# A change to a kernel

A Trainium2 kernel in Tile. Each change is traced through the code before it is run; then its result is given, and at the end why.

## The inputs

From the reference program:

~~~python
D_MODEL = 1024
BATCH = 1
SEQ = 1024
DEPTH = 1
DEC_BATCH = 1
DEC_SEQ = 32
PAST_LEN = 512
CHUNK = 64
N_META = 16
N_HEADS = 8
QK_NOPE = 128
QK_ROPE = 64
V_DIM = 128
QK_DIM = QK_NOPE + QK_ROPE
Q_LORA = 384
KV_LORA = 256
D_SSM = D_MODEL
SSM_GROUP = 16
N_GROUPS = D_SSM // SSM_GROUP
SSM_STATE = 64
D_FF = 4 * D_MODEL
Q_BLOCK = 128
ROPE_THETA = 10000.0
EPS = 1e-6
ATTN_SCALE = QK_DIM ** -0.5
NEG_INF = -1e30
O_KV = Q_LORA
O_KR = O_KV + KV_LORA
O_SSM = O_KR + QK_ROPE
O_GA = O_SSM + D_SSM
O_GB = O_GA + D_MODEL
IN_COLS = O_GB + D_MODEL
kernel_name = "mla_s5_gated_streaming_encoder_step"
~~~

The reference program's inputs, by name, type and shape:

~~~text
x_prompt: float32 [1, 1024, 1024]
x_sample: float32 [1, 32, 1024]
cache_latent: float32 [1, 1, 512, 256]
cache_krope: float32 [1, 1, 512, 64]
cache_meta_latent: float32 [1, 1, 16, 256]
cache_meta_krope: float32 [1, 1, 16, 64]
state_ssm_re: float32 [1, 1, 64, 64]
state_ssm_im: float32 [1, 1, 64, 64]
meta_tokens: float32 [16, 1024]
norm_mix: float32 [1, 1024]
w_in: float32 [1, 1024, 3776]
q_lora_norm: float32 [1, 384]
w_uq: float32 [1, 384, 8, 192]
q_nope_norm: float32 [1, 128]
q_rope_norm: float32 [1, 64]
kv_lora_norm: float32 [1, 256]
k_rope_norm: float32 [1, 64]
w_ukv: float32 [1, 256, 8, 256]
k_nope_norm: float32 [1, 128]
w_o_attn: float32 [1, 8, 128, 1024]
ssm_a_re: float32 [1, 64, 64]
ssm_a_im: float32 [1, 64, 64]
ssm_log_dt: float32 [1, 64]
ssm_b_re: float32 [1, 64, 64, 16]
ssm_b_im: float32 [1, 64, 64, 16]
ssm_c_re: float32 [1, 64, 16, 64]
ssm_c_im: float32 [1, 64, 16, 64]
ssm_d: float32 [1, 1024]
w_glu_v: float32 [1, 1024, 1024]
w_glu_g: float32 [1, 1024, 1024]
w_out: float32 [1, 1024, 1024]
norm_mlp: float32 [1, 1024]
w_mlp_up: float32 [1, 1024, 4096]
w_mlp_down: float32 [1, 4096, 1024]
~~~

## The kernel

This version passes the check below. Parts that the changes do not touch are left out, as marked.

~~~python
from contextlib import ExitStack
import math
import numpy as np
import concourse.bass as bass
import concourse.tile as tile
from concourse import mybir
from concourse._compat import with_exitstack
F32 = mybir.dt.float32
F32R = mybir.dt.float32r
BF16 = mybir.dt.bfloat16
I32 = mybir.dt.int32
AF = mybir.ActivationFunctionType
ALU = mybir.AluOpType
AX = mybir.AxisListType
PSUM = bass.MemoryType.PSUM
DRAM = bass.MemoryType.DRAM
D = 1024
SEQ = 1024
NM = 16
DS = 32
PAST = 512
H = 8
QL = 384
KL = 256
NQ = 704
T = 8
KC = 134
NT = T * KC
KQ = 132
NQT = T * KQ
CH = [(0, 358), (358, 358), (716, 356)]
CQ = [(0, 352), (352, 352), (704, 352)]
KEYS = 1616
K_EX = 1040
K_CA = 1104
NORM = ("vector","vector","vector")
G3 = [(0, 3), (3, 3), (6, 2)]
GQ = [(t0 * KQ, nt * KQ) for t0, nt in G3]
EPS = 1e-6
SCALE = 192 ** -0.5
NEG = -1e30
GELU_C = math.sqrt(2.0 / math.pi)
TWO_PI_HI = 6.28125
TWO_PI_LO = 2.0 * math.pi - 6.28125
ROUND = 12582912.0
# ... lines 46 to 61 left out
    ident = np.eye(128, dtype=np.float32)
# ... lines 63 to 68 left out
def tile_layer(ctx: ExitStack, tc: tile.TileContext, a: dict, o: list, dbg=None):
    nc = tc.nc
    dbg = dbg or {}
    cst = ctx.enter_context(tc.tile_pool(name="cst", bufs=1))
    wp = ctx.enter_context(tc.tile_pool(name="wp", bufs=2))
    dr = ctx.enter_context(tc.tile_pool(name="dr", bufs=1, space=DRAM))
    ident = cst.tile([128, 128], F32, name="ident")
    nc.sync.dma_start(ident, a["c_ident"])
    def dscr(name, n, shape=(128, NQT)):
        return [dr.tile(list(shape), F32, name=f"{name}{i}") for i in range(n)]
# ... lines 79 to 83 left out
    def put(name, idx, src):
        if name in dbg:
            nc.sync.dma_start(dbg[name][idx], src)
    def split(hi, lo, src, hi_eng, lo_eng):
        if hi_eng is nc.scalar:
            nc.scalar.activation(hi, src, AF.Copy)
        else:
            hi_eng.tensor_copy(hi, src)
        lo_eng.tensor_tensor(lo, src, hi.bitcast(F32), ALU.subtract)
# ... lines 93 to 96 left out
    class Weights:
        def __init__(self, units):
            self.units, self.raw, self.hl, self.n = units, {}, {}, 0
        def load(self, i):
            if i >= len(self.units) or i in self.raw or i in self.hl:
                return
            src, kt, m = self.units[i]
            raw = wp.tile([128, 1152], F32, tag="raw", name="raw", bufs=2)
            nc.sync.dma_start(
                raw[:, :kt * m].rearrange("p (k m) -> p k m", k=kt), src.rearrange("(k p) m -> p k m", p=128)
            )
            self.raw[i] = raw
        def split(self, i):
            if i >= len(self.units) or i in self.hl:
                return
            self.load(i)
            src, kt, m = self.units[i]
            n = kt * m
            raw = self.raw.pop(i)
            wh = wp.tile([128, 1152], F32R, tag="wh", name="wh")
            wl = wp.tile([128, 1152], F32R, tag="wl", name="wl")
            split(wh[:, :n], wl[:, :n], raw[:, :n], nc.scalar, nc.gpsimd)
            v = lambda t: t[:, :n].rearrange("p (k m) -> p k m", k=kt)
            self.hl[i] = (v(wh), v(wl))
        def get(self, split_ahead=True):
            i = self.n
            self.n += 1
            self.split(i)
            if split_ahead:
                self.load(i + 1)
                self.split(i + 1)
            self.load(i + 1)
            self.load(i + 2)
            return self.hl.pop(i)
    def col(w, m, M=128):
        return w[:, m * 128:m * 128 + M]
# ... lines 133 to 138 left out
        w0, M = (m * 128, 128 if m < 5 else 64) if kind == "z" else (NQ + 1024 * "uab".index(kind) + m * 128, 128)
# ... lines 140 to 144 left out
    NG, GK = 8, 4
# ... lines 146 to 149 left out
    for q in range(NG):
        if q + 1 < NG:
            units += ups(q + 1, [0])
        units += [(col(flat("w_mlp_down")[q * 512:(q + 1) * 512], m), GK, 128) for m in range(8)]
        if q + 1 < NG:
            units += ups(q + 1, range(1, GK))
    ws = Weights(units)
    def lin(pool, tag, wh, wl, xh, xl, kt, M=128, chunks=CQ):
        ps = [pool.tile([128, 512], F32, tag=tag, name=tag) for _ in chunks]
        for k in range(kt):
            for p, (w, x) in enumerate(((wh, xh), (wh, xl), (wl, xh))):
                for (c0, n), pt in zip(chunks, ps):
                    nc.tensor.matmul(
                        pt[:M, :n], lhsT=w[:, k, :], rhs=x(k, c0, n),
                        start=(k == 0 and p == 0), stop=(k == kt - 1 and p == 2),
                    )
        return [(c0, n, pt[:M, :n]) for (c0, n), pt in zip(chunks, ps)]
    def rsqrt(pool, v, shape, tag, cap=None):
        R, n = shape
        y, hv, t = (pool.tile([128, cap or n], F32, tag=tag + x, name=tag + x)[:R, :n] for x in "yht")
        e = nc.vector
        e.tensor_scalar(y.bitcast(I32), v.bitcast(I32), -0.5, float(0x5f3759df), op0=ALU.mult, op1=ALU.add)
        e.tensor_scalar(hv, v, -0.5, None, op0=ALU.mult)
        for _ in range(3):
            e.tensor_tensor(t, y, y, ALU.mult)
            e.tensor_tensor(t, t, hv, ALU.mult)
            e.scalar_tensor_tensor(y, t, 1.5, y, op0=ALU.add, op1=ALU.mult)
        return y
    def bcast(ap, n):
        return bass.AP(tensor=ap.tensor, offset=ap.offset, ap=[[0, n]] + [list(x) for x in ap.ap[1:]])
    x_p = a["x_prompt"].rearrange("o (k t) d -> t (o k) d", t=T)
    x_s = a["x_sample"].rearrange("o l d -> (o l) d")
    xes, ges = ExitStack(), ExitStack()
    xnp = xes.enter_context(tc.tile_pool(name="xn", bufs=1, side="right"))
    gps = ges.enter_context(tc.tile_pool(name="gps", bufs=5, space=PSUM))
    with tc.tile_pool(name="s5", bufs=1) as sp, tc.tile_pool(name="sps", bufs=3, space=PSUM) as sps:
        xh = xnp.tile([128, 8, NT], F32R, name="xh")
        xl = xnp.tile([128, 8, NT], F32R, name="xl")
        xfull = [lambda k, c0, n, x=x: x[:, k, c0:c0 + n] for x in (xh, xl)]
        xout = [lambda k, c0, n, x=x: x[:, k].rearrange("p (t c) -> p t c", t=T)[:, c0 // KQ:(c0 + n) // KQ, 0:KQ]
                for x in (xh, xl)]
        def finish(kind, m, M, outs, st):
            for c0, n, ps in outs:
                if kind in "ab":
                    nc.scalar.activation(st[:M, c0:c0 + n], ps, AF.Tanh, scale=0.5)
                else:
                    nc.scalar.activation(st[:M, c0:c0 + n], ps, AF.Copy)
        dst_d = {"u": u_d, "a": ta_d, "b": tb_d, "z": z_d}
        stage = [lambda: sp.tile([128, NT], F32, tag="gst", name="gst", bufs=2)]
        def run_unit(kind, m):
            wh, wl = ws.get()
            M = 64 if (kind, m) == ("z", 5) else 128
            st = stage[0]()
            if kind == "u" or (kind == "z" and m > 2):
                finish(kind, m, M, lin(gps, "acc", wh, wl, *xfull, 8, M, CH), st)
                nc.sync.dma_start(dst_d[kind][m][:M], st[:M])
            else:
                finish(kind, m, M, lin(gps, "acc", wh, wl, *xout, 8, M, GQ), st)
                nc.sync.dma_start(dst_d[kind][m][:, :NQT], st[:, :NQT])
        warm = sp.tile([128, 1], F32, name="warm")
        nc.vector.memset(warm, 0.0)
        nc.scalar.activation(warm, warm, AF.Square)
        gbc = sp.tile([128, D], F32, tag="Gs", name="gbc")
        nc.scalar.dma_start(gbc, bcast(a["norm_mix"], 128))
        X = {}
        spare = iter([("M", 2)] * 2 + [("U", 2)] * 2 + [("Y", 3)] * 3 + [("A", 1), ("Bt", 1)])
        def load_x(t):
            tag, bufs = next(spare)
            X[t] = sp.tile([128, D], F32, tag=tag, name="X", bufs=bufs)[:128 if t < 8 else 48]
            if t < 8:
                nc.sync.dma_start(X[t], x_p[t])
            else:
                nc.sync.dma_start(X[t][0:32], x_s)
                nc.sync.dma_start(X[t][32:48], a["meta_tokens"])
        groups = [(8, 0), (1, 2), (3, 4), (5, 6, 7)]
        for ts in groups:
            for t in ts:
                load_x(t)
            if ts[0] in (1, 3):
                ws.load(ts[0] // 2)
            n = len(ts)
            ss = sp.tile([128, 3], F32, tag="ss", name="ss", bufs=2)[:, :n]
            if ts[0] == 8:
                nc.vector.memset(ss, 1.0)
            for e, t in enumerate(ts):
                sq = sp.tile([128, D], F32, tag="clm", name="sq", bufs=2)
# ... lines 236 to 239 left out
            for e, t in enumerate(ts):
                R = X[t].shape[0]
# ... lines 242 to 246 left out
                if t < 8:
                    for q in range(2):
                        pt = sps.tile([128, 4, 128], F32, tag="sp", name="sp")
# ... lines 250 to 253 left out
                else:
                    pt = sps.tile([128, 8, 6, 8], F32, tag="sp", name="sp")
# ... lines 256 to 269 left out
        with ExitStack() as _:
            del w_units[:2]
            run_unit(*w_units.pop(0))
            def cmul(eng, outr, outi, ar, ai, br, bi, t1, t2, neg=False):
                eng.tensor_tensor(t1, ar, br, ALU.mult)
                eng.tensor_tensor(t2, ai, bi, ALU.mult)
                eng.tensor_tensor(outr, t1, t2, ALU.subtract)
                eng.tensor_tensor(t1, ar, bi, ALU.mult)
                eng.tensor_tensor(t2, ai, br, ALU.mult)
                if neg:
                    nc.vector.scalar_tensor_tensor(outi, t1, -1.0, t2, op0=ALU.mult, op1=ALU.subtract)
                else:
                    eng.tensor_tensor(outi, t1, t2, ALU.add)
            V = nc.vector
            ld = sp.tile([32, 5, 128], F32, name="ld")
# ... lines 285 to 288 left out
            ldt = sp.tile([32, 2, 1], F32, name="ldt")
            nc.sync.dma_start(ldt[:, :, 0], a["ssm_log_dt"].rearrange("o (gp g2) -> (o gp) g2", g2=2))
            V.tensor_copy(ld[:, 4].rearrange("p (a b) -> p a b", a=2), ldt.to_broadcast([32, 2, 64]))
            pp = sps.tile([128, 512], F32, tag="sp", name="sp")
            for q in range(5):
                nc.tensor.transpose(pp[:, 32 * q:32 * q + 32], ld[:, q], ident[:32, :32])
            prm = sp.tile([128, 5, 32], F32, name="prm")
            V.tensor_copy(prm, pp[:, :160].rearrange("p (a b) -> p a b", a=5))
            ar, ai, str_, sti = prm[:, 0], prm[:, 1], prm[:, 2], prm[:, 3]
            tmp = sp.tile([128, 12, 32], F32, name="tmp")
# ... lines 299 to 314 left out
            pw = sp.tile([128, 2, 9, 32], F32, name="pw")
            pc = sp.tile([128, 2, 4, 32], F32, name="pc")
# ... lines 317 to 320 left out
            P = lambda q: (pw[:, 0, q], pw[:, 1, q])
# ... lines 322 to 341 left out
            mg8 = sp.tile([128, 32, 1], F32, name="mg8")
# ... lines 343 to 345 left out
            ek = sp.tile([128, 2, 8, 32], F32, name="ek")
# ... lines 347 to 355 left out
            bb = sp.tile([128, 2, 32, 16], F32, tag="W", name="bb")
            for q, nme in enumerate(("ssm_b_re", "ssm_b_im")):
                nc.sync.dma_start(bb[:, q], a[nme].rearrange("o (gp g2) n c -> (o g2 n) gp c", g2=2))
            bt = sp.tile([128, 2, 32, 16], F32, tag="wxt", name="bt")
            fb = lambda x: x[:, :, None].to_broadcast([128, 32, 16])
            bbar = sp.tile([128, 2, 32, 16], F32, name="bbar")
            cmul(V, bbar[:, 0], bbar[:, 1], fb(fr), fb(fi), bb[:, 0], bb[:, 1], bt[:, 0], bt[:, 1])
            bd = sp.tile([128, 2, 4, 2, 16], F32, name="bd")
            V.memset(bd, 0.0)
            ctr = sp.tile([128, 2, 32, 16], F32, name="ctr")
            for q, nme in enumerate(("ssm_c_re", "ssm_c_im")):
                cl = sp.tile([128, 4, 2, 64], F32, tag="clt", name="cl")
# ... lines 368 to 371 left out
                pp = sps.tile([128, 512], F32, tag="sp", name="sp")
# ... lines 373 to 377 left out
            m16 = sp.tile([128, 16], F32, name="m16")
            nc.sync.dma_start(m16, a["c_m16"])
            dd = sp.tile([128, 8], F32, name="dd")
            ddr = sp.tile([8, 128], F32, name="ddr")
            nc.sync.dma_start(ddr, a["ssm_d"].rearrange("o (j p) -> (o j) p", p=128))
            pp = sps.tile([128, 512], F32, tag="sp", name="sp")
            nc.tensor.transpose(pp[:, 0:8], ddr, ident[:8, :8])
            V.tensor_copy(dd, pp[:, 0:8])
            ext = sp.tile([128, 15, 16], F32, name="ext")
            V.memset(ext[:, 0:7], 0.0)
            xs = sp.tile([128, 2, 4, 136], F32, name="xs")
            V.memset(xs[:, :, :, 0:1], 0.0)
            fin = sp.tile([128, 2, 32, 2], F32, name="fin")
            hold = {}
            def st0(j):
                gs = slice(4 * j, 4 * j + 4)
                U = sp.tile([128, 8, KC], F32, tag="U", name="U", bufs=2)
                for g in range(8):
                    nc.sync.dma_start(U[:, g], u_d[j][16 * g:16 * g + 16].rearrange("c (s k) -> s c k", s=T))
                tb = sp.tile([128, 2, 4, 136], F32, tag="tb", name="tb")
                tt = sp.tile([128, 2, 4, 64], F32, tag="tt", name="tt")
                G = nc.gpsimd
# ... lines 400 to 408 left out
                cl = sp.tile([128, 2, 4, 9, 16], F32, tag="clm", name="clm", bufs=2)
                ct = sp.tile([128, 2, 4, 9, 16], F32, tag="clt", name="clt")
                wx = sp.tile([128, 2, 4, 8, 16], F32, tag="wxt", name="wxt")
# ... lines 412 to 421 left out
            def st1(j):
                cl, wx = hold[j]["cl"], hold[j]["wx"]
                W = sp.tile([128, 2, 4, 128], F32, tag="W", name="W")
                for q in range(2):
                    pp = sps.tile([128, 4, 128], F32, tag="sp", name="sp")
# ... lines 427 to 433 left out
                pk = sps.tile([128, 512], F32, tag="sp", name="sp")
# ... lines 435 to 445 left out
                M = sp.tile([128, 8, 128], F32, tag="M", name="M", bufs=2)
# ... lines 447 to 450 left out
            def st2(j):
                gs = slice(4 * j, 4 * j + 4)
                U, tb, W = hold[j]["U"], hold[j]["tb"], hold[j]["W"]
                G = nc.gpsimd
                for g in range(4):
                    px = sps.tile([128, 512], F32, tag="sp", name="sp")
# ... lines 457 to 470 left out
                A = sp.tile([128, 2, 4, 136], F32, tag="A", name="A")
                Bt = sp.tile([128, 2, 4, 136], F32, tag="Bt", name="Bt")
                cosb = fl(tb)[:, 0:1].to_broadcast([128, 2, 544])
                sinb = fl(tb)[:, 1:2].to_broadcast([128, 2, 544])
                L = sp.tile([128, 4, 136], F32, tag="L", name="L")
# ... lines 476 to 482 left out
                Gs = sp.tile([128, 2, 4, 136], F32, tag="Gs", name="Gs")
# ... lines 484 to 488 left out
                hb = sp.tile([128, 2, 4, KQ], F32, tag="hb", name="hb")
# ... lines 490 to 496 left out
            def st3(j):
                hj = hold.pop(j)
                U, M, cl, hb = hj["U"], hj["M"], hj["cl"], hj["hb"]
                Y = sp.tile([128, 8, KQ], F32, tag="Y", name="Y", bufs=3)
                for gs in ((0, 2, 4), (1, 3, 5), (6,), (7,)):
                    py = sps.tile([128, 512], F32, tag="sp", name="sp")
# ... lines 503 to 516 left out
                yt = sp.tile([128, NQT], F32, tag="Y", name="yt", bufs=3)
                nc.sync.dma_start(yt, y_d[j])
                hold[j] = dict(yt=yt)
            def st4(j):
                yt = hold[j]["yt"]
                w = sp.tile([128, NQT], F32, tag="Y", name="gw", bufs=3)
                nc.scalar.activation(w, yt, AF.Square)
                V.tensor_scalar(w, w, GELU_C * 0.044715, GELU_C, op0=ALU.mult, op1=ALU.add)
                nc.gpsimd.tensor_tensor(w, w, yt, ALU.mult)
                hold[j]["w"] = w
            def st5(j):
                yt, w = hold[j]["yt"], hold[j]["w"]
                nc.scalar.activation(w, w, AF.Tanh)
                V.scalar_tensor_tensor(w, w, 1.0, yt, op0=ALU.add, op1=ALU.mult)
                nc.sync.dma_start(s_d[j], w)
                put("y", j, yt)
                put("s", j, w)
# ... lines 534 to 543 left out
            pp = sps.tile([128, 512], F32, tag="sp", name="sp")
# ... lines 545 to 547 left out
            fo = sp.tile([32, 4, 128], F32, name="fo")
# ... lines 549 to 554 left out
    with tc.tile_pool(name="gl", bufs=1) as gl, tc.tile_pool(name="prp", bufs=3, space=PSUM) as prp:
        sh = gl.tile([128, 8, NQT], F32R, name="sh")
        sl = gl.tile([128, 8, NQT], F32R, name="sl")
        def gst():
            return gl.tile([128, NT], F32, tag="st", name="st", bufs=3)
# ... lines 560 to 570 left out
        kr_es = ctx.enter_context(tc.tile_pool(name="kr", bufs=1, side="right"))
        es = ExitStack()
        atc = es.enter_context(tc.tile_pool(name="atc", bufs=1, side="right"))
        cqh = atc.tile([128, 3, NQT], F32R, name="cqh")
        cql = atc.tile([128, 3, NQT], F32R, name="cql")
        ckh = atc.tile([128, 2, 1600], F32R, name="ckh")
        ckl = atc.tile([128, 2, 1600], F32R, name="ckl")
        qc = atc.tile([128, 9, 64], F32, name="qc")
        qs_ = atc.tile([128, 9, 64], F32, name="qs_")
        gn = atc.tile([128, 128], F32, name="gn")
        krs = kr_es.tile([128, KEYS], F32R, name="krs")
        krl = kr_es.tile([64, KEYS], F32R, name="krl")
        mq = kr_es.tile([1, 128], BF16, name="mq")
        mk = kr_es.tile([1, 64], BF16, name="mk")
        mrow = kr_es.tile([1, 96], BF16, name="mrow")
        ones = gl.tile([128, 128], F32R, name="ones")
        gcol = gl.tile([128, 5], F32, name="gcol")
        cex = gl.tile([128, 2, 48], F32, name="cex")
        lat_o = o[2].rearrange("a b (k t) c -> t (a b k) c", t=T)
        def pp():
            return prp.tile([128, 512], F32, tag="pp", name="pp")
        def prep_init():
            onesf = gl.tile([128, 128], F32, tag="t0", name="onesf")
            nc.vector.memset(onesf, 1.0)
            nc.vector.tensor_copy(ones, onesf)
            grow = gl.tile([5, 128], F32, tag="t1", name="grow")
            nc.sync.dma_start(grow[0:3], a["q_lora_norm"].rearrange("o (m p) -> (o m) p", p=128))
            nc.sync.dma_start(grow[3:5], a["kv_lora_norm"].rearrange("o (m p) -> (o m) p", p=128))
            pt = pp()
            nc.tensor.transpose(pt[:, 0:5], grow, ident[:5, :5])
            nc.vector.tensor_copy(gcol, pt[:, 0:5])
        def prep_const():
# ... lines 603 to 609 left out
            gk = gl.tile([128, 128], F32, tag="t0", name="gk")
            nc.sync.dma_start(gk, bcast(a["k_nope_norm"], 128))
            nc.vector.tensor_tensor(gn, gn, gk, ALU.mult)
            rp = gl.tile([128, 2, 9, 64], F32, tag="pz", name="rp", bufs=1)
            nc.sync.dma_start(rp, a["c_rope"])
            gr = gl.tile([128, 64], F32, tag="t1", name="gr")
# ... lines 616 to 620 left out
        def prep_lat(seg, g):
# ... lines 622 to 624 left out
            z = gl.tile([128, 3, 402], F32, tag="pz", name="pz", bufs=1)[:, :nm, :n]
            sq = gl.tile([128, 402], F32, tag="psq", name="psq")[:, :n]
            ac = gl.tile([128, 402], F32, tag="pac", name="pac")[:, :n]
# ... lines 628 to 632 left out
            hi = gl.tile([128, 402], F32R, tag="phi", name="phi")[:, :n]
            lo = gl.tile([128, 402], F32R, tag="plo", name="plo")[:, :n]
# ... lines 635 to 649 left out
            for t in range(nt):
# ... lines 651 to 653 left out
                ot = gl.tile([128, KL], F32, tag="plat", name="plat", bufs=2)
# ... lines 655 to 660 left out
            if g == 2:
# ... lines 662 to 664 left out
                ot = gl.tile([128, KL], F32, tag="plat", name="plat", bufs=2)
# ... lines 666 to 669 left out
        kn = gl.tile([128, 9, 64], F32, name="kn")
        def prep_kr1():
# ... lines 672 to 678 left out
            ze = gl.tile([64, 48], F32, tag="t0", name="ze")
# ... lines 680 to 686 left out
            sq = gl.tile([128, 9, 64], F32, tag="ksq", name="ksq")
            nc.scalar.activation(sq, kn, AF.Square, scale=0.125)
            ms = gl.tile([128, 9], F32, tag="kms", name="kms")
# ... lines 690 to 692 left out
            rope = gl.tile([128, 2, 9, 64], F32, tag="pz", name="rope", bufs=1)
            nc.sync.dma_start(rope, a["c_ropet"])
            gkr = gl.tile([128, 64], F32, tag="t1", name="gkr")
# ... lines 696 to 706 left out
        def kr_put(pt, R, dsts):
            for d in dsts:
                h_, l_ = d(krs), d(krl)
                nc.scalar.activation(h_, pt[:, :R], AF.Copy)
                nc.vector.tensor_tensor(l_, pt[0:64, :R], d(krs)[0:64].bitcast(F32), ALU.subtract)
        def dup_tr(src, R):
            dup = gl.tile([128, 2, 64], F32, tag="dup", name="dup", bufs=2)[:R]
            nc.gpsimd.tensor_copy(dup, src[:, None, :].to_broadcast([R, 2, 64]))
            pt = pp()
            nc.tensor.transpose(pt[:, :R], dup.rearrange("p a b -> p (a b)"), ident[:R, :R])
            return pt
        def prep_kr2(ts):
            for t in ts:
                if t < 8:
                    pt = dup_tr(kn[:, t], 128)
                    kr_put(pt, 128, [lambda x: x[:, 16:1040].rearrange("p (c t) -> p t c", t=T)[:, t, :]])
                else:
                    pt = dup_tr(kn[:48, 8], 48)
                    kr_put(pt, 48, [lambda x: x[:, K_EX:K_EX + 48]])
                    kr_put(pt, 16, [lambda x: x[:, 0:16]])
        def prep_cache(i):
            R = 128 if i < 4 else 16
            zc = gl.tile([128, KL], F32, tag="plat", name="zc", bufs=2)[:R]
            zr = gl.tile([128, 64], F32, tag="t1", name="zr")[:R]
# ... lines 731 to 750 left out
        def prep():
            if preps:
                for f, *x in preps.pop(0):
                    f(*x)
        for m in range(8):
# ... lines 756 to 763 left out
            for c0, n, ps in lin(gps, "acc", wh, wl, shk, slk, 8):
                c = slice(c0, c0 + n)
                nc.vector.scalar_tensor_tensor(tg[:, c], tg[:, c], 1.0, ps, op0=ALU.add, op1=ALU.mult)
            nc.vector.scalar_tensor_tensor(tg, tbt, 1.0, tg, op0=ALU.add, op1=ALU.mult)
            nc.sync.dma_start(e2_d[m], tg)
            prep()
    ges.close()
    with tc.tile_pool(name="at", bufs=1) as at, tc.tile_pool(name="aps", bufs=1, space=PSUM) as aps:
        kth = at.tile([128, 2, KEYS], F32R, name="kth")
        ktl = at.tile([128, 2, KEYS], F32R, name="ktl")
        vt = [at.tile([128, 2, 2, 128], F32R, name=f"vt{i}") for i in range(14)]
        vtile = lambda p, kt: vt[13 if kt == 8 and p % 2 else kt]
        rr = {}
        def load_o(hi, lo, q, h):
            nc.sync.dma_start(lo[:, q].bitcast(F32), o_d[h])
            split(hi[:, q], lo[:, q], lo[:, q].bitcast(F32), nc.scalar, nc.vector)
        def pj():
            return aps.tile([128, 512], F32, tag="pj", name="pj", bufs=3)
        with tc.tile_pool(name="aw", bufs=2) as aw:
            wq_h, wk_h, qhold, pend = {}, {}, {}, {}
            G = nc.gpsimd
            def weights_k(p):
                if p < 4:
                    wk_h[p] = ws.get(split_ahead=False)
            def weights_q(p):
                if p < 4:
                    wq_h[p] = ws.get(split_ahead=False)
            def key0(kt):
                return 16 + 128 * kt if kt < 8 else (K_EX if kt == 8 else K_CA + 128 * (kt - 9))
            def rsqrt_pool(v, R, n):
                y, hv, t = (aw.tile([128, 4], F32, tag="gk" + x, name="gk" + x)[:R, :n] for x in "yht")
                G.tensor_scalar(y.bitcast(I32), v.bitcast(I32), -0.5, float(0x5f3759df), op0=ALU.mult, op1=ALU.add)
                G.tensor_scalar(hv, v, -0.5, None, op0=ALU.mult)
                for _ in range(3):
                    G.tensor_tensor(t, y, y, ALU.mult)
                    G.tensor_tensor(t, t, hv, ALU.mult)
                    G.tensor_scalar(t, t, 1.5, None, op0=ALU.add)
                    G.tensor_tensor(y, y, t, ALU.mult)
                return y
            def k1(p, kts, early=False):
# ... lines 804 to 806 left out
                E = nc.vector if early else G
                R = 64 if kts[0] == 8 else 128
                st = {}
                def one(e, kt):
                    kh, kl = wk_h[p]
                    if e == 0:
                        st["ms"] = aw.tile([128, 4], F32, tag="kms", name="kms")[:R, :2 * n]
                        if early:
                            st["kn"] = aw.tile([128, 1040], F32, tag="S", name="ke", bufs=5)[:, :512].rearrange(
                                "p (a b c) -> p a b c", a=2, b=2)[:R]
                        else:
                            st["kn"] = aw.tile([128, 2, 2, 128], F32, tag="kn", name="kn")[:R]
# ... lines 819 to 830 left out
                    for h in range(2):
                        sq = aw.tile([128, 128], F32, tag="ksq", name="ksq", bufs=1)[:R]
                        nc.scalar.activation(sq, kn[:, e, h], AF.Square, scale=128 ** -0.5,
                                             accum_out=ms[:, 2 * e + h:2 * e + h + 1])
                def stats():
                    ms, kn = st["ms"], st["kn"][:, :n]
                    E.tensor_scalar(ms, ms, EPS, None, op0=ALU.add)
                    rs = rsqrt(aw, ms, [R, 2 * n], "gk", 4) if early else rsqrt_pool(ms, R, 2 * n)
                    rs = rs.rearrange("p (e h) -> p e h", h=2)
                    E.tensor_tensor(kn, kn, rs[:, :, :, None].to_broadcast([R, n, 2, 128]), ALU.mult)
                    pend["k", p, kts[0]] = st["kn"]
                return [(lambda e=e, kt=kt: one(e, kt)) for e, kt in enumerate(kts)] + [stats]
            def k2(p, kts):
# ... lines 844 to 846 left out
                R = 64 if kts[0] == 8 else 128
                def go():
                    kn = pend.pop(("k", p, kts[0]))
                    pt = pj().rearrange("p (h e r) -> p h e r", h=2, e=2)
                    for h in range(2):
                        for e in range(n):
                            nc.tensor.transpose(pt[:, h, e, :R], kn[:, e, h], ident[:R, :R])
                    k0 = key0(kts[0])
                    src = pt.rearrange("p h e r -> p h (e r)")[:, :, :n * R] if n == 2 else pt[:, :, 0, :R]
                    split(kth[:, :, k0:k0 + n * R], ktl[:, :, k0:k0 + n * R], src, nc.scalar, nc.vector)
                    if kts[0] == 8:
                        split(kth[:, :, 0:16], ktl[:, :, 0:16], pt[:, :, 0, :16], nc.scalar, nc.vector)
                return [go]
            def q1(p, ts):
# ... lines 861 to 864 left out
                R = 128 if i0 < 8 else 32
                st = {}
                def one(e, i):
                    uqh, uql = wq_h[p]
                    if e == 0:
                        st["m3"] = aw.tile([128, 4, 3], F32, tag="qm3", name="qm3")[:R, :2 * n]
                        st["qt"] = aw.tile([128, 2, 2, 2, 128], F32, tag="qt", name="qt", bufs=1)[:R]
                        st["rr"] = aw.tile([128, 2, 2, 64], F32, tag="rr", name="rr", bufs=1)[:R]
# ... lines 873 to 880 left out
                    sq = aw.tile([128, 6, 64], F32, tag="qsq", name="qsq", bufs=1)[:R]
                    nc.scalar.activation(sq.rearrange("p a c -> p (a c)"), ps[:R, :384], AF.Square, scale=128 ** -0.5)
                    nc.vector.tensor_reduce(st["m3"][:, 2 * e:2 * e + 2].rearrange("p a b -> p (a b)"), sq, AX.X, ALU.add)
                def stats():
                    m3, qt, rr = st["m3"], st["qt"], st["rr"][:, 0:n]
                    ms = aw.tile([128, 8], F32, tag="qms", name="qms")[:R, :4 * n]
# ... lines 887 to 898 left out
                    r2 = aw.tile([128, 2, 2, 64], F32, tag="r2", name="r2", bufs=1)[:R, 0:n]
# ... lines 900 to 907 left out
            def q2(p, ts):
                if p > 3:
                    return []
                R = 128 if ts[0] < 8 else 32
                def one(e, i):
# ... lines 913 to 917 left out
                    qh = aw.tile([128, 2, 2, 128], F32R, tag="qh", name="qh", bufs=4)
                    ql = aw.tile([128, 2, 128], F32R, tag="ql", name="ql", bufs=4)
# ... lines 920 to 929 left out
            def scores(p, h, i, k0, n, R, out, norm):
# ... lines 931 to 934 left out
                def chunk(c):
                    qh, ql = qhold[p, i]
                    if c == 0:
                        st["S"] = aw.tile([128, 1040], F32, tag="S", name="S", bufs=5)
                        st["mx"] = aw.tile([128, 4], F32, tag="mx", name="mx", bufs=4)[:R]
# ... lines 940 to 943 left out
                    ps = aps.tile([128, 512], F32, tag="S", name="Sp", bufs=2)
# ... lines 945 to 961 left out
                    sm = aw.tile([128, 4], F32, tag="sm", name="sm", bufs=4)[:R]
# ... lines 963 to 973 left out
            def unit_a(u):
                p, m, h = u
                if p > 3:
                    return []
                pend["S", u] = out = []
                if m == 4:
                    return scores(p, h, 8, K_EX, 576, 32, out, NORM[2])
                return [s for b in range(2)
                        for s in scores(p, h, 2 * m + b, 0, 128 * (2 * m + b + 1) + 16, 128, out, NORM[b])]
            def unit_b(u):
                p, m, h = u
                if p > 3:
                    return []
                return extra_b(u) if m == 4 else pv_b(u)
            def pv_b(u):
# ... lines 989 to 991 left out
                def group(g):
                    Ss = pend["S", u]
                    if g == 0:
                        st["po"] = aps.tile([128, 512], F32, tag="po", name="po", bufs=1)
                    pt = aps.tile([128, 2, 256], F32, tag="pt", name="pt", bufs=2)
                    ph = aw.tile([128, 2, 256], F32R, tag="ph", name="ph", bufs=2)
                    pl = aw.tile([128, 2, 256], F32R, tag="pl", name="pl", bufs=2)
# ... lines 999 to 1012 left out
                    st["groups"].append([(vtile(p, kt)[:, h, w], x[:, e]) for e, kt in enumerate(kts)
                                         for w, x in ((0, ph), (0, pl), (1, ph))])
                def meta():
                    Ss = pend["S", u]
                    pm = aps.tile([128, 2, 256], F32, tag="pt", name="pt", bufs=2)
                    for b in range(2):
                        nc.tensor.transpose(pm[0:16, 0, 128 * b:128 * b + 128], Ss[b][:, 0:16], ident)
                    mh = aw.tile([16, 256], F32R, tag="mh", name="mh", bufs=1)
                    ml = aw.tile([16, 256], F32R, tag="ml", name="ml", bufs=1)
                    split(mh, ml, pm[0:16, 0], nc.scalar, nc.vector)
                    st["groups"].append([(vtile(p, 8)[0:16, h, w], x) for w, x in ((0, mh), (0, ml), (1, mh))])
                def mm(last):
# ... lines 1025 to 1029 left out
                    if last:
                        oh = aw.tile([128, T, 32], F32, tag="oh", name="oh", bufs=2)
# ... lines 1032 to 1038 left out
                N_ = len(prod)
# ... lines 1040 to 1045 left out
            def extra_b(u):
                p, m, h = u
                st = {}
                def tr():
                    S = pend.pop(("S", u))[0]
                    pt = aps.tile([128, 512], F32, tag="pt", name="pt", bufs=2)
                    for e in range(5):
                        R = 64 if e == 0 else 128
                        c0 = 0 if e == 0 else 64 + 128 * (e - 1)
                        nc.tensor.transpose(pt[:R, 32 * e:32 * e + 32], S[:32, c0:c0 + R], ident[:32, :32])
                    ph = aw.tile([128, 160], F32R, tag="ph", name="peh")
                    pl = aw.tile([128, 160], F32R, tag="pl", name="pel")
                    split(ph[:64, 0:32], pl[:64, 0:32], pt[:64, 0:32], nc.scalar, nc.vector)
                    split(ph[:, 32:160], pl[:, 32:160], pt[:, 32:160], nc.scalar, nc.vector)
                    st["p"] = (ph, pl)
                def mm():
                    po = aps.tile([128, 512], F32, tag="po", name="po", bufs=1)
                    for e in range(5):
                        R = 64 if e == 0 else 128
                        for q, x in enumerate(st["p"]):
                            nc.tensor.matmul(po[:32, :256], lhsT=x[:R, 32 * e:32 * e + 32],
                                             rhs=vtile(p, 8 + e)[:R, h].rearrange("p a b -> p (a b)"),
                                             start=(e == 0 and q == 0), stop=(e == 4 and q == 1))
                    oe = aw.tile([32, 128], F32, tag="oe", name="oe", bufs=1)
                    nc.scalar.activation(oe, po[:32, 0:128], AF.Copy)
                    nc.vector.tensor_tensor(oe, oe, po[:32, 128:256], ALU.add)
                    st["oe"] = oe
                def back():
                    pt = aps.tile([128, 512], F32, tag="pt", name="pt", bufs=2)
                    nc.tensor.transpose(pt[:, 0:32], st["oe"], ident[:32, :32])
                    oh = aw.tile([128, T, 32], F32, tag="oh", name="oh", bufs=2)
                    nc.scalar.activation(oh[:, :, 0:4].rearrange("p t c -> p c t"),
                                         pt[:, 0:32].rearrange("p (c t) -> p c t", t=T), AF.Copy)
                    nc.sync.dma_start(
                        o_d[2 * p + h].rearrange("p (t c) -> p t c", t=T)[:, :, 128:132], oh[:, :, 0:4])
                return [tr, mm, back]
            def merge(*streams):
                ev = []
                for w, (lo, hi, steps) in enumerate(streams):
                    for q, s in enumerate(steps):
                        ev.append((lo + (hi - lo) * (q + 0.5) / len(steps), w, q, s))
                for *_, s in sorted(ev, key=lambda x: x[:3]):
                    s()
# ... lines 1089 to 1097 left out
            for p in range(4):
                U = [(p, m, h) for m in (4, 3, 2, 1, 0) for h in range(2)] + [(p + 1, 4, 0)]
                N = p + 1
                E, M_, L_ = (0., .4), (.3, .7), (.5, 1.)
# ... lines 1102 to 1113 left out
                for k in range(10):
                    if p == 3 and k == 7:
                        es.close()
                        rr["a"] = ctx.enter_context(tc.tile_pool(name="ra", bufs=1, side="right"))
                        rr["ha"] = rr["a"].tile([128, 6, NQT], F32R, name="ha")
                        rr["la"] = rr["a"].tile([128, 6, NQT], F32R, name="la")
                        for h in range(6):
                            load_o(rr["ha"], rr["la"], h, h)
                    if p == 3 and k == 8:
                        ws.split(ws.n)
                    if k == 1 and p:
                        weights_k(N)
# ... lines 1126 to 1128 left out
    rp_ = ctx.enter_context(tc.tile_pool(name="rr", bufs=1, side="right"))
    rhb = rp_.tile([128, 2, NQT], F32R, name="rhb")
    rlb = rp_.tile([128, 2, NQT], F32R, name="rlb")
    rstd = rp_.tile([128, NQT], F32, name="rstd")
    g2 = rp_.tile([128, 8], F32, name="g2")
    rh = lambda k, c0, n: (rr["ha"][:, k] if k < 6 else rhb[:, k - 6])[:, c0:c0 + n]
    rl = lambda k, c0, n: (rr["la"][:, k] if k < 6 else rlb[:, k - 6])[:, c0:c0 + n]
    st_ = ctx.enter_context(tc.tile_pool(name="stt", bufs=1))
    acp = ctx.enter_context(tc.tile_pool(name="acp", bufs=6, space=PSUM))
    tpp = ctx.enter_context(tc.tile_pool(name="tpp", bufs=2, space=PSUM))
    for h in (6, 7):
        load_o(rhb, rlb, h - 6, h)
    with tc.tile_pool(name="mg", bufs=1) as mg:
        g2r = mg.tile([8, 128], F32, name="g2r")
        nc.sync.dma_start(g2r, a["norm_mlp"].rearrange("o (j p) -> (o j) p", p=128))
        pp = tpp.tile([128, 512], F32, tag="tp", name="tp")
        nc.tensor.transpose(pp[:, 0:8], g2r, ident[:8, :8])
        nc.vector.tensor_copy(g2, pp[:, 0:8])
        mh_ = mg.tile([128, 8, NQT], F32R, name="mh_")
        ml_ = mg.tile([128, 8, NQT], F32R, name="ml_")
        for m in range(8):
            wh, wl = ws.get()
            tat = mg.tile([128, NQT], F32, tag="st", name="st", bufs=3)
            nc.sync.dma_start(tat, ta_d[m])
            e2t = mg.tile([128, NQT], F32, tag="st", name="st", bufs=3)
            nc.sync.dma_start(e2t, e2_d[m])
            for c0, n, ps in lin(acp, "acc", wh, wl, rh, rl, 8):
                c = slice(c0, c0 + n)
                nc.vector.scalar_tensor_tensor(tat[:, c], tat[:, c], 1.0, ps, op0=ALU.add, op1=ALU.mult)
                nc.vector.scalar_tensor_tensor(tat[:, c], e2t[:, c], 0.5, tat[:, c], op0=ALU.mult, op1=ALU.add)
                split(mh_[:, m, c], ml_[:, m, c], tat[:, c], nc.scalar, nc.vector)
        sqa = rstd
        for m in range(8):
            wh, wl = ws.get()
            h2 = mg.tile([128, NQT], F32, tag="st", name="st", bufs=3)
            hv = h2.rearrange("p (t c) -> p t c", t=T)
            for q in range(2):
                xm = mg.tile([128, 4, 128], F32, tag="xm", name="xm", bufs=1)
                for t in range(4):
                    nc.sync.dma_start(xm[:, t], x_p[4 * q + t][:, m * 128:(m + 1) * 128])
                pt = tpp.tile([128, 4, 128], F32, tag="tp", name="tp")
# ... lines 1170 to 1172 left out
            xe = mg.tile([32, 128], F32, tag="xe", name="xe", bufs=1)
            nc.sync.dma_start(xe, x_s[:, m * 128:(m + 1) * 128])
            pt = tpp.tile([128, 512], F32, tag="tp", name="tp")
            nc.tensor.transpose(pt[:, 0:32], xe, ident[:32, :32])
            nc.scalar.activation(
                h2.rearrange("p (t c) -> p c t", t=T)[:, 128:132, :],
                pt[:, 0:32].rearrange("p (c t) -> p c t", t=T), AF.Copy,
            )
            for c0, n, ps in lin(acp, "acc", wh, wl, lambda k, c0, n: mh_[:, k, c0:c0 + n], lambda k, c0, n: ml_[:, k, c0:c0 + n], 8):
                c = slice(c0, c0 + n)
                nc.vector.scalar_tensor_tensor(h2[:, c], ps, 0.5, h2[:, c], op0=ALU.mult, op1=ALU.add)
                nc.scalar.activation(rh(m, c0, n), h2[:, c], AF.Copy, scale=g2[:, m:m + 1])
                nc.vector.scalar_tensor_tensor(rl(m, c0, n), h2[:, c], g2[:, m:m + 1], rh(m, c0, n).bitcast(F32),
                                               op0=ALU.mult, op1=ALU.subtract)
            nc.sync.dma_start(h_d[m], h2)
# ... lines 1188 to 1190 left out
            else:
                sq = mg.tile([128, NQT], F32, tag="sq", name="sq", bufs=1)
                nc.scalar.activation(sq, h2, AF.Square, scale=1.0 / 32.0)
                nc.vector.tensor_tensor(sqa, sqa, sq, ALU.add)
    one = st_.tile([128, 1], F32, name="one")
    nc.vector.memset(one, 1.0)
    pt = tpp.tile([128, 512], F32, tag="tp", name="tp")
    blk = [(128 * i, min(128, NQT - 128 * i)) for i in range(9)]
    for i, (c0, n) in enumerate(blk):
        nc.tensor.matmul(pt[:n, i:i + 1], lhsT=sqa[:, c0:c0 + n], rhs=one, start=True, stop=True)
    ms = st_.tile([128, 9], F32, name="ms")
# ... lines 1202 to 1205 left out
    for g in range(3):
        pt = tpp.tile([128, 512], F32, tag="tp", name="tp")
        b = blk[4 * g:4 * g + 4]
        for c0, n in b:
# ... lines 1210 to 1214 left out
    with tc.tile_pool(name="ml", bufs=1) as ml:
        yacc = ml.tile([128, 8, NQT], F32, name="yacc")
# ... lines 1217 to 1219 left out
        def up(f):
            wh, wl = ws.get()
            ah = ml.tile([128, NQT], F32R, tag="ah", name="ah", bufs=5)
            al = ml.tile([128, NQT], F32R, tag="al", name="al", bufs=5)
            for c0, n, ps in lin(acp, "acc", wh, wl, rh, rl, 8):
                c = slice(c0, c0 + n)
                t = ml.tile([128, 352], F32, tag="t", name="t", bufs=2)[:, :n]
                nc.vector.scalar_tensor_tensor(t, ps, 0.0, rstd[:, c], op0=ALU.max, op1=ALU.mult)
                nc.scalar.activation(t, t, AF.Square)
                split(ah[:, c], al[:, c], t, nc.scalar, nc.vector)
            ring[f] = (ah, al)
        y_o = o[0].rearrange("b (k t) d -> (b k) t d", t=T)
        y_s = o[1].rearrange("b l d -> (b l) d")
        def down(q):
            for m in range(8):
                wh, wl = ws.get()
                fs = [ring[q * GK + k] for k in range(GK)]
                for c0, n, ps in lin(acp, "acc", wh, wl, lambda k, c0, n: fs[k][0][:, c0:c0 + n], lambda k, c0, n: fs[k][1][:, c0:c0 + n], GK):
                    c = slice(c0, c0 + n)
                    nc.vector.tensor_tensor(yacc[:, m, c], ps, yacc[:, m, c], ALU.add)
                if q == NG - 1:
                    yv = yacc[:, m].rearrange("p (t c) -> p t c", t=T)
                    for b in range(2):
                        pt = tpp.tile([128, 4, 128], F32, tag="tp", name="tp")
                        for t in range(4):
                            nc.tensor.transpose(pt[:, t], yv[:, 4 * b + t, 0:128], ident)
                        yo = ml.tile([128, 4, 128], F32, tag="yo", name="yo", bufs=2)
                        nc.scalar.activation(yo, pt, AF.Copy)
                        nc.sync.dma_start(y_o[:, 4 * b:4 * b + 4, m * 128:(m + 1) * 128], yo)
                    pt = tpp.tile([128, 4, 128], F32, tag="tp", name="tp")
                    ys = ml.tile([128, 32], F32, tag="ys", name="ys")
# ... lines 1251 to 1255 left out
                    yo = ml.tile([128, 4, 128], F32, tag="yo", name="yo", bufs=2)
# ... lines 1257 to 1267 left out
_INS = ['x_prompt', 'x_sample', 'cache_latent', 'cache_krope', 'cache_meta_latent', 'cache_meta_krope',
# ... lines 1269 to 1272 left out
_OUTS = [(1, 1024, 1024), (1, 32, 1024), (1, 1, 1024, 256), (1, 1, 1024, 64), (1, 1, 16, 256), (1, 1, 16, 64),
         (1, 1, 64, 64), (1, 1, 64, 64), (1, 1, 32, 256), (1, 1, 32, 64), (1, 1, 64, 64), (1, 1, 64, 64)]
def kernel(**inputs):
# ... lines 1276 to 1279 left out
    arrays, args, outs = {}, {}, []
    host = {n: np.ascontiguousarray(inputs[n]) for n in _INS}
    host.update(consts())
    for name, x in host.items():
        arrays[f"in_{name}_dram"] = x
        args[name] = nc.dram_tensor(f"in_{name}_dram", x.shape, mybir.dt.from_np(x.dtype), kind="ExternalInput").ap()
    for i, shape in enumerate(_OUTS):
        outs.append(nc.dram_tensor(f"out_{i}_dram", shape, F32, kind="ExternalOutput").ap())
# ... lines 1288 to 1292 left out
~~~

## The check

Each version is built for the chip and then run in the instruction-level simulator with its race detector on. The run must end, and the outputs must be finite and agree with the reference within bounds. A version can fail by a data race, a semaphore race, a deadlock, NaN or inf, wrong values, a read of memory that it has not written, or a refusal by the build. The simulator fills memory that was never written with NaN and refuses most reads of bytes that still belong to an earlier tile. Tile gives a tile its slot at its first write; tiles of one tag take their slots in the order in which the code first writes them, while other ready work may be reordered; a deadlock over slots is found when the kernel is built.

## Change 1, to the kernel above

~~~diff
--- before.py
+++ after.py
@@ -73,7 +73,6 @@
     wp = ctx.enter_context(tc.tile_pool(name="wp", bufs=2))
     dr = ctx.enter_context(tc.tile_pool(name="dr", bufs=1, space=DRAM))
     ident = cst.tile([128, 128], F32, name="ident")
-    nc.sync.dma_start(ident, a["c_ident"])
     def dscr(name, n, shape=(128, NQT)):
         return [dr.tile(list(shape), F32, name=f"{name}{i}") for i in range(n)]
     u_d, y_d, s_d = dscr("ud", 8, (128, NT)), dscr("yd", 8), dscr("sd", 8)
@@ -154,9 +153,8 @@
         if q + 1 < NG:
             units += ups(q + 1, range(1, GK))
     ws = Weights(units)
-    def lin(pool, tag, wh, wl, xh, xl, kt, M=128, chunks=CQ):
-        ps = [pool.tile([128, 512], F32, tag=tag, name=tag) for _ in chunks]
-        for k in range(kt):
+    def lin_part(ps, wh, wl, xh, xl, ks, kt, M, chunks):
+        for k in ks:
             for p, (w, x) in enumerate(((wh, xh), (wh, xl), (wl, xh))):
                 for (c0, n), pt in zip(chunks, ps):
                     nc.tensor.matmul(
@@ -164,6 +162,9 @@
                         start=(k == 0 and p == 0), stop=(k == kt - 1 and p == 2),
                     )
         return [(c0, n, pt[:M, :n]) for (c0, n), pt in zip(chunks, ps)]
+    def lin(pool, tag, wh, wl, xh, xl, kt, M=128, chunks=CQ):
+        ps = [pool.tile([128, 512], F32, tag=tag, name=tag) for _ in chunks]
+        return lin_part(ps, wh, wl, xh, xl, range(kt), kt, M, chunks)
     def rsqrt(pool, v, shape, tag, cap=None):
         R, n = shape
         y, hv, t = (pool.tile([128, cap or n], F32, tag=tag + x, name=tag + x)[:R, :n] for x in "yht")
@@ -210,7 +211,6 @@
         nc.vector.memset(warm, 0.0)
         nc.scalar.activation(warm, warm, AF.Square)
         gbc = sp.tile([128, D], F32, tag="Gs", name="gbc")
-        nc.scalar.dma_start(gbc, bcast(a["norm_mix"], 128))
         X = {}
         spare = iter([("M", 2)] * 2 + [("U", 2)] * 2 + [("Y", 3)] * 3 + [("A", 1), ("Bt", 1)])
         def load_x(t):
@@ -221,12 +221,16 @@
             else:
                 nc.sync.dma_start(X[t][0:32], x_s)
                 nc.sync.dma_start(X[t][32:48], a["meta_tokens"])
-        groups = [(8, 0), (1, 2), (3, 4), (5, 6, 7)]
+        groups = [(0,), (8, 1), (2, 3), (4, 5), (6, 7)]
         for ts in groups:
             for t in ts:
                 load_x(t)
-            if ts[0] in (1, 3):
-                ws.load(ts[0] // 2)
+                if t == 0:
+                    nc.sync.dma_start(ident, a["c_ident"])
+                if t == 8:
+                    nc.sync.dma_start(gbc, bcast(a["norm_mix"], 128))
+            if ts[0] in (2, 4):
+                ws.load(ts[0] // 2 - 1)
             n = len(ts)
             ss = sp.tile([128, 3], F32, tag="ss", name="ss", bufs=2)[:, :n]
             if ts[0] == 8:
@@ -768,6 +772,7 @@
             nc.sync.dma_start(e2_d[m], tg)
             prep()
     ges.close()
+    pjp = ctx.enter_context(tc.tile_pool(name="pjp", bufs=3, space=PSUM))
     with tc.tile_pool(name="at", bufs=1) as at, tc.tile_pool(name="aps", bufs=1, space=PSUM) as aps:
         kth = at.tile([128, 2, KEYS], F32R, name="kth")
         ktl = at.tile([128, 2, KEYS], F32R, name="ktl")
@@ -776,9 +781,9 @@
         rr = {}
         def load_o(hi, lo, q, h):
             nc.sync.dma_start(lo[:, q].bitcast(F32), o_d[h])
-            split(hi[:, q], lo[:, q], lo[:, q].bitcast(F32), nc.scalar, nc.vector)
+            split(hi[:, q], lo[:, q], lo[:, q].bitcast(F32), nc.scalar, nc.gpsimd if h < 6 else nc.vector)
         def pj():
-            return aps.tile([128, 512], F32, tag="pj", name="pj", bufs=3)
+            return pjp.tile([128, 512], F32, tag="pj", name="pj")
         with tc.tile_pool(name="aw", bufs=2) as aw:
             wq_h, wk_h, qhold, pend = {}, {}, {}, {}
             G = nc.gpsimd
@@ -1126,6 +1131,10 @@
                     if k == 5:
                         weights_q(N)
                     merge((0., .6, unit_a(U[k + 1])), (.05, 1., unit_b(U[k])), *slots[k])
+            wo0 = ws.get(split_ahead=False)
+            part = lambda q: lambda k, c0, n: rr["hl"[q] + "a"][:, k, c0:c0 + n]
+            ps0 = [pj() for _ in CQ]
+            lin_part(ps0, *wo0, part(0), part(1), range(6), 8, 128, CQ)
     rp_ = ctx.enter_context(tc.tile_pool(name="rr", bufs=1, side="right"))
     rhb = rp_.tile([128, 2, NQT], F32R, name="rhb")
     rlb = rp_.tile([128, 2, NQT], F32R, name="rlb")
@@ -1134,7 +1143,11 @@
     rh = lambda k, c0, n: (rr["ha"][:, k] if k < 6 else rhb[:, k - 6])[:, c0:c0 + n]
     rl = lambda k, c0, n: (rr["la"][:, k] if k < 6 else rlb[:, k - 6])[:, c0:c0 + n]
     st_ = ctx.enter_context(tc.tile_pool(name="stt", bufs=1))
-    acp = ctx.enter_context(tc.tile_pool(name="acp", bufs=6, space=PSUM))
+    acp = ctx.enter_context(tc.tile_pool(name="acp", bufs=3, space=PSUM))
+    turn = [0]
+    def lin2(*x):
+        turn[0] ^= 1
+        return lin(*((acp, "acc") if turn[0] else (pjp, "pj")), *x)
     tpp = ctx.enter_context(tc.tile_pool(name="tpp", bufs=2, space=PSUM))
     for h in (6, 7):
         load_o(rhb, rlb, h - 6, h)
@@ -1147,12 +1160,16 @@
         mh_ = mg.tile([128, 8, NQT], F32R, name="mh_")
         ml_ = mg.tile([128, 8, NQT], F32R, name="ml_")
         for m in range(8):
-            wh, wl = ws.get()
+            wh, wl = ws.get() if m else wo0
             tat = mg.tile([128, NQT], F32, tag="st", name="st", bufs=3)
             nc.sync.dma_start(tat, ta_d[m])
             e2t = mg.tile([128, NQT], F32, tag="st", name="st", bufs=3)
             nc.sync.dma_start(e2t, e2_d[m])
-            for c0, n, ps in lin(acp, "acc", wh, wl, rh, rl, 8):
+            if m:
+                outs = lin2(wh, wl, rh, rl, 8)
+            else:
+                outs = lin_part(ps0, wh, wl, rh, rl, (6, 7), 8, 128, CQ)
+            for c0, n, ps in outs:
                 c = slice(c0, c0 + n)
                 nc.vector.scalar_tensor_tensor(tat[:, c], tat[:, c], 1.0, ps, op0=ALU.add, op1=ALU.mult)
                 nc.vector.scalar_tensor_tensor(tat[:, c], e2t[:, c], 0.5, tat[:, c], op0=ALU.mult, op1=ALU.add)
@@ -1178,7 +1195,7 @@
                 h2.rearrange("p (t c) -> p c t", t=T)[:, 128:132, :],
                 pt[:, 0:32].rearrange("p (c t) -> p c t", t=T), AF.Copy,
             )
-            for c0, n, ps in lin(acp, "acc", wh, wl, lambda k, c0, n: mh_[:, k, c0:c0 + n], lambda k, c0, n: ml_[:, k, c0:c0 + n], 8):
+            for c0, n, ps in lin2(wh, wl, lambda k, c0, n: mh_[:, k, c0:c0 + n], lambda k, c0, n: ml_[:, k, c0:c0 + n], 8):
                 c = slice(c0, c0 + n)
                 nc.vector.scalar_tensor_tensor(h2[:, c], ps, 0.5, h2[:, c], op0=ALU.mult, op1=ALU.add)
                 nc.scalar.activation(rh(m, c0, n), h2[:, c], AF.Copy, scale=g2[:, m:m + 1])
@@ -1221,7 +1238,7 @@
             wh, wl = ws.get()
             ah = ml.tile([128, NQT], F32R, tag="ah", name="ah", bufs=5)
             al = ml.tile([128, NQT], F32R, tag="al", name="al", bufs=5)
-            for c0, n, ps in lin(acp, "acc", wh, wl, rh, rl, 8):
+            for c0, n, ps in lin2(wh, wl, rh, rl, 8):
                 c = slice(c0, c0 + n)
                 t = ml.tile([128, 352], F32, tag="t", name="t", bufs=2)[:, :n]
                 nc.vector.scalar_tensor_tensor(t, ps, 0.0, rstd[:, c], op0=ALU.max, op1=ALU.mult)
@@ -1234,7 +1251,7 @@
             for m in range(8):
                 wh, wl = ws.get()
                 fs = [ring[q * GK + k] for k in range(GK)]
-                for c0, n, ps in lin(acp, "acc", wh, wl, lambda k, c0, n: fs[k][0][:, c0:c0 + n], lambda k, c0, n: fs[k][1][:, c0:c0 + n], GK):
+                for c0, n, ps in lin2(wh, wl, lambda k, c0, n: fs[k][0][:, c0:c0 + n], lambda k, c0, n: fs[k][1][:, c0:c0 + n], GK):
                     c = slice(c0, c0 + n)
                     nc.vector.tensor_tensor(yacc[:, m, c], ps, yacc[:, m, c], ALU.add)
                 if q == NG - 1:
~~~

### Trace

1. The hunks in order.
 - The load of `ident` leaves the top of the kernel.
 - `lin` becomes `lin_part` (a range `ks` of k over given PSUM tiles) plus a wrapper.
 - The load of `gbc` (tag "Gs", [128, 1024]) leaves its place before the groups.
 - `groups` changes from `[(8, 0), (1, 2), (3, 4), (5, 6, 7)]` to `[(0,), (8, 1), (2, 3), (4, 5), (6, 7)]`. `ident` is loaded after `load_x(0)` and `gbc` after `load_x(8)`, both on sync. `ws.load` moves to the groups that start with 2 and 4.
 - A new PSUM pool `pjp` (3 banks) replaces the "pj" tag of `aps`.
 - `load_o` uses gpsimd for the low part when h < 6.
 - At the end of attention come `wo0`, `ps0` and a partial `lin_part` over k = 0..5.
 - `acp` shrinks from 6 to 3 banks. `lin2` alternates between `acp` and `pjp`.
 - Unit m = 0 finishes `ps0` with k = 6, 7. Three further calls become `lin2`.

2. `ident`. Its first printed readers are the transposes of the groups loop and those on `pp`. In the first trip `ts = (0,)`, `load_x(0)` is followed by `nc.sync.dma_start(ident, a["c_ident"])`, before the second inner loop with the transposes. `warm` does not touch it. The write precedes the first printed read.

3. `gbc`. The tile is created by `gbc = sp.tile([128, D], F32, tag="Gs", name="gbc")`. After the change its only printed write is `nc.sync.dma_start(gbc, bcast(a["norm_mix"], 128))` under `if t == 8`. By hand:
 - Trip 1, `ts = (0,)`: `load_x(0)` and the load of `ident`. `t == 8` is false. Then the square and statistics, then the second loop with e = 0, t = 0: `R = 128`, the left-out lines 242 to 246, and the transposes into `pt` for q = 0, 1.
 - Trip 2, `ts = (8, 1)`: `load_x(8)`, and only now the load of `gbc`.
 - Trips 3 to 5, `(2, 3)`, `(4, 5)`, `(6, 7)`: nothing more is written to it.

4. Is `gbc` needed in trip 1? The reader lies in left-out lines, so it cannot be quoted. The layout limits where it can be. `gbc` holds `norm_mix` along the free axis, repeated over 128 partitions. This matches `X[t]`, [token, d], before the transposes. After them d lies on partitions in `xh` and `xl`, and a free-axis gain no longer fits. Every printed `finish`, `lin` and weight split applies no such gain, and tag "Gs" is reused later by `Gs`. The product with `norm_mix` therefore belongs to lines 236 to 246, run for each t, t = 0 included. In the old order the load stood before the whole loop. In the new order the read for t = 0 is traced one trip before the only write.

5. Could scheduling place the write first? Dependencies are recorded as instructions are traced. A read traced before a write gives a write-after-read edge, which holds the DMA behind the read. No earlier write exists for the read to depend on, and the tile gets its slot only at its first write. Reordering of ready work cannot repair that. The read has no written bytes behind it.

6. The other startup numbers. `spare` yields 9 tags: M twice, U twice, Y three times, A, Bt. The new order loads 1 + 2 + 2 + 2 + 2 = 9 tiles, so none is missing. `ss` is [128, 3] cut to n = 1 or 2. The memset to 1.0 still covers the group that starts with 8, whose tile has 48 rows. `ws.load(2 // 2 - 1)` loads unit 0 and `ws.load(4 // 2 - 1)` unit 1, as `ws.load(1 // 2)` and `ws.load(3 // 2)` did. This closes.

7. PSUM banks. During attention `pjp` holds 3 and `aps` holds S 2, po 1, pt 2, which gives 8. The Trainium skill's page "PSUM — Partial Sum Buffer" states 8 banks per partition. Afterwards `pjp` 3, `acp` 3 and `tpp` 2 again give 8. `ges.close()` frees the 5 banks of `gps` before `pjp` opens, and `prp` is closed by then. The sum fits.

8. The split accumulation. `ps0` is three "pj" tiles, one bank each. The first call has k = 0..5 with `start` at k = 0, p = 0. The second has k = 6, 7 with `stop` at k = 7, p = 2. That PSUM page says that a clearing matmul in the same bank and quadrant would spoil an open group. Between the calls only `tpp` and other banks are written: the transpose of `g2r` goes to "tp". `lin2` first runs at m = 1 with `turn` = 1, thus `acp`; `pjp` comes at m = 2, after the reads of `outs` at m = 0. No cycle or overwrite appears.

9. Operands of the partial call. `"hl"[q] + "a"` names `rr["ha"]` and `rr["la"]`, each [128, 6, NQT] and filled for h = 0..5 at p = 3, k = 7. k stays at most 5. For k = 6, 7, `rh` and `rl` reach `rhb` and `rlb`, filled by `load_o` for h = 6, 7 before m = 0. At p = 3 `weights_k(4)` and `weights_q(4)` take nothing, so `ws.split(ws.n)` at k = 8 prepares the unit that `wo0` takes. At m = 1 `get` splits unit i into the second slot and i + 1 into the slot of `wo0`, whose last matmuls were traced at m = 0. This closes.

10. Gpsimd in `load_o`: the low part subtracts SBUF `hi.bitcast(F32)` from SBUF `lo`, into SBUF. The skill's rule that GpSimd cannot access PSUM is not touched, since no operand lies there. The PSUM splits in `k2`, `tr` and `meta` keep vector.

11. Weighing. The later hunks close on banks, slots and accumulation flags. The fault met first is `gbc`: trip `(0,)` needs the gain, while its load stands under `t == 8` in trip `(8, 1)`. The reader is in unprinted lines, but the layout puts it ahead of the transposes of t = 0 on every schedule. The forecast is a read of memory never written; NaN in the outputs or a refusal by the builder is a less likely label for the same fault.

Verdict before the run: it reads memory that it has not written, or goes out of bounds (chance of passing: 10 in 100).

### Result

The version read memory that it had not written, or went out of bounds.

~~~text
RuntimeError: Attempt to read data for sbuf tensor gbc_159 (id: 10) accessed memory that's uninitialized
~~~

## Why change 1 failed

Another version passed the same check. Against the failing version:

~~~diff
--- before.py
+++ after.py
@@ -226,9 +226,8 @@
             for t in ts:
                 load_x(t)
                 if t == 0:
+                    nc.scalar.dma_start(gbc, bcast(a["norm_mix"], 128))
                     nc.sync.dma_start(ident, a["c_ident"])
-                if t == 8:
-                    nc.sync.dma_start(gbc, bcast(a["norm_mix"], 128))
             if ts[0] in (2, 4):
                 ws.load(ts[0] // 2 - 1)
             n = len(ts)
~~~

The message names `gbc`. The tile is created before the groups, but the change removed `nc.scalar.dma_start(gbc, bcast(a["norm_mix"], 128))` from there. Its only printed write became the load under `if t == 8`.

The change also split the old first group `(8, 0)` into `(0,)` and `(8, 1)`. Trip 1 loads `X[0]` and `ident`, then runs both per-tile loops for tile 0. Trip 2 is the first to load `gbc`. The reader is not printed and the message does not name it; likely it is the `norm_mix` product on `X[0]` in the left-out lines. When that read is traced, no write of `gbc` exists to depend on. The later DMA can only be ordered behind the read.

The rule comes from the check's stated terms and the message: a version can fail by a read of memory that it has not written.

The repair puts the load under `if t == 0`, ahead of tile 0's work, and drops the `t == 8` one. The read then depends on a real write of all 128 rows, so this is a cure. Moving the load to the scalar queue is not what cures it.

A chip would likely be harmed too (not run): the code orders no load before that read, so tile 0 would be scaled by whatever bytes the slot held.

The trace in hindsight. The forecast was right, by the true cause. Step 3 decided it by running the trips by hand: `t == 8` is false in trip `(0,)`, and the sole load comes in trip `(8, 1)`. Step 5 added that scheduling cannot move a later-traced write ahead of the read. One wording in step 2 is false: it calls the transposes of the groups loop printed readers of `ident`, but they lie in left-out lines, and only their `pt` tiles are printed. The first printed reader of `ident` is the transpose of `ld[:, q]` into `pp`. The verdict does not rest on this.

Step 4 inferred the reader from the layout, since the lines are left out. The message confirms that `gbc` was read unwritten, though not by which instruction. The result also settles the doubt in step 11 about the label: the build accepted the kernel and the simulator stopped it on uninitialized memory. The passing version keeps the bank sharing, the split accumulation and the gpsimd subtract, so those parts pass in the simulator. That settles nothing about the chip.

To carry over. When a change reorders loop groups and also ties the load of a shared constant to one particular index, run the first trip by hand and check that the load is traced before the first iteration that needs the constant.
